# A change to a kernel

A Trainium2 kernel in raw Bass. Each change is traced through the code before it is run; then its result is given, and at the end why.

## The inputs

From the reference program:

~~~python
D_MODEL = 1024
BATCH = 1
SEQ = 256
DEPTH = 2
N_MIXERS = 2
DN_HEADS = 8
DN_HEAD_DIM = 128
DN_DIM = DN_HEADS * DN_HEAD_DIM
DN_CONV = 4
DN_CHUNK = 64
DN_IN = 4 * DN_DIM + 2 * DN_HEADS
MB_HEADS = 8
MB_HEAD_DIM = D_MODEL // MB_HEADS
MB_DIM = MB_HEADS * MB_HEAD_DIM
MB_BLOCK = 256
MB_TOPK = 3
MB_QCHUNK = 16
D_FF = 4 * D_MODEL
RMS_EPS = 1e-6
N_DN_LAYERS = (DEPTH + 1) // 2
N_MB_LAYERS = DEPTH // 2
DEPTH_2 = 1
CHUNK = 64
Q_BLOCK = 128
MEM_LEN = 256
HEAD_DIM = 64
BR_W = 512
N_BRANCH = 4
A_HEADS = BR_W // (2 * HEAD_DIM)
F_HEADS = BR_W // HEAD_DIM
CONV_W = BR_W
CONV_K = 31
SC_W = BR_W
SC_K = 3
IN_COLS = 3 * BR_W + (3 * BR_W + F_HEADS) + 2 * CONV_W + 3 * SC_W
X_HEADS = 4
X_HEAD_DIM = 128
X_W = X_HEADS * X_HEAD_DIM
D_FF_2 = 2816
FFN_K = 3
EPS = 1e-6
_drawn_inputs = setup_inputs
def setup_inputs(seed=0):
    out = dict(first_inputs(seed))
    for name, value in second_inputs(seed + 1).items():
        if name != "x":
            out[name + "_2"] = value
    return out
def setup_inputs(seed=0):
    import zlib
    import numpy as np
    out = dict(_drawn_inputs(seed))
    spreads = {}
    factors = {'dn_out_norm_g': 3.51,
     'b_fgt_2': 33.992,
     'lam_q1_2': 7.963,
     'lam_k1_2': 5.698,
     'lam_k2_2': 5.034,
     'diff_norm_2': 2.888,
     'b_glu_2': 8.0,
     'conv_dw_b_2': 4.078,
     'conv_ln_g_2': 2.929,
     'conv_ln_b_2': 8.0,
     'b_gate_2': 8.0,
     'ffn_dw_b_2': 3.634,
     'mlp_norm_g': 2.805}
    for name, (base, spread) in spreads.items():
        noise = np.random.default_rng([zlib.crc32(name.encode()), seed]).standard_normal(out[name].shape)
        drawn = base * np.exp(spread * noise) if base else spread * noise
        out[name] = __import__('jax').numpy.asarray(drawn.astype(out[name].dtype))
    for name, factor in factors.items():
        out[name] = (out[name] * factor).astype(out[name].dtype)
    return out
~~~

## The kernel

This version passes the check below. Parts that the changes do not touch are left out, as marked.

~~~python
from contextlib import ExitStack
import concourse.bass as bass
from concourse import mybir
F32 = mybir.dt.float32
F32R = mybir.dt.float32r
I32 = mybir.dt.int32
ALU = mybir.AluOpType
ACT = mybir.ActivationFunctionType
AX = mybir.AxisListType.X
P = 128
T = 256
NT = T // P
# ... lines 13 to 21 left out
    def __init__(self, sem, value, step=0):
        self.sem, self.value, self.step = sem, value, step
# ... lines 24 to 26 left out
class Signal:
    def __init__(self, sem):
        self.sem, self.count = sem, 0
    def next(self):
        self.count += 1
        return Mark(self.sem, self.count)
    def many(self, n):
        return [self.next() for _ in range(n)]
    def loop(self, iterations, n):
        out = [Mark(self.sem, self.count + k + 1, n) for k in range(n)]
        self.count += n * iterations
        return out
class Use:
    def __init__(self, bank, n, step=0):
        self.bank, self.n, self.step, self.ps = bank, n, step, bank.ps
        self.filled, self.freed = bank.filled, bank.freed
# ... lines 43 to 47 left out
        self.ps, self.filled, self.freed, self.count = ps, filled, freed, 0
    def use(self):
        self.count += 1
        return Use(self, self.count - 1)
# ... lines 52 to 57 left out
        self.sem, self.n = sem, 0
    def add(self, k):
        self.n += k
        return k
# ... lines 62 to 73 stand in the diff
class Norm:
    def __init__(self, act_tile, dve_before, dve_after, pool_tile, g, pe=None, act_parts=None, dve_parts=None,
                 parts=None, ready=None, pe_tile=None, act_part=None, dve_part=None, dve_half=None, hi=None):
# ... lines 77 to 90 left out
def build(nc, A, out):
    ctx = ExitStack()
    with ctx:
        def sb(name, shape, dt=F32, c=ctx):
            return c.enter_context(nc.sbuf_tensor(name, shape, dt))
        def sem(name):
            return ctx.enter_context(nc.semaphore(name))
# ... lines 98 to 100 left out
        xparts = sb("xparts", [P, 2, KT, T], F32R)
        xhi, xlo = xparts[:, 0], xparts[:, 1]
        hhi = sb("hhi", [P, 2, 2, T], F32R)
        hlo = sb("hlo", [P, 2, 2, T], F32R)
        h = sb("h", [P, NT, D])
        gain = sb("gain", [P, 2, D])
        smh, sml = (x.rearrange("p a b t -> p (a b t)").rearrange("p (k n) -> p k n", k=KT) for x in (hhi, hlo))
# ... lines 108 to 114 stand in the diff
        fmask = masks[:, 384:768]
        dn_lower = sb("dn_lower", [P, P])
        smo = sb("smo", [P, 64])
        sm = sb("sm", [P, 256])
        common = sb("common", [P, 9848])
        head_rows = sb("head_rows", [P, 512])
# ... lines 121 to 130 left out
        G, O = banks[:4], banks[4:]
# ... lines 132 to 144 left out
        norm_kinds = [[Signal(sem(f"{kind}_{what}")) for what in ("sums", "means", "roots")]
                      for kind in ("turned", "product", "in_place")]
# ... lines 147 to 159 left out
        def f32(ap):
            return ap.bitcast(F32)
# ... lines 162 to 165 left out
        def features(W, col, row=0):
# ... lines 167 to 169 left out
        def rows(W, row):
# ... lines 171 to 193 left out
        def split_hi(act, U, n=0, i=0):
# ... lines 195 to 202 left out
            nc.scalar.activation(whi[:, s, :], raw[:, r, :], ACT.Copy).then_inc(hi_ready, 1)
        def split_lo(dve, U, n=0, i=0):
# ... lines 205 to 209 left out
            nc.vector.tensor_tensor(wlo[:, s, :], raw[:, V % RAW, :], f32(whi[:, s, :]),
                                    ALU.subtract).then_inc(lo_ready, 1)
        first_in, first_hi, first_lo = sem("first_in"), Signal(sem("first_hi")).next(), Signal(sem("first_lo")).next()
# ... lines 213 to 221 left out
        def first_split_lo(dve, half):
# ... lines 223 to 226 left out
            nc.vector.tensor_tensor(wlo[:, 0, FIRST[half]], raw[:, 0, FIRST[half]], f32(whi[:, 0, FIRST[half]]),
                                    ALU.subtract).then_inc(lo_ready if half else first_lo.sem, 1)
        def first_product(pe, use, norm):
            wh, wl = wview(whi, 0, KT), wview(wlo, 0, KT)
            pe.wait_ge(use.freed, use.n)
            for half in range(2):
# ... lines 233 to 249 left out
                for f, k in tiles:
                    fs = slice(f * P, (f + 1) * P)
                    pe.matmul(use.ps[:, f * T:(f + 1) * T], wl[:, k, fs], xhi[:, k, :], start=False, stop=False,
                              skip_group_check=True)
# ... lines 254 to 260 left out
        def mm3(pe, o, shi, slo, mhi, mlo, first, last, begins_unit=False):
# ... lines 262 to 274 left out
        def narrow_copy(act, use, n):
            act.wait_ge(use.filled, use.n + 1)
            nc.scalar.activation(head_rows[0:n, 0:T], use.ps[0:n, 0:T], ACT.Copy).then_inc(use.freed, 1)
# ... lines 278 to 304 left out
        def gemm_features(pe, U, use, ahi, alo, n=0, i=0, kts=KT, wk0=0, begins=True, norm=None):
# ... lines 306 to 392 left out
        def tile_product(pe, U, tok, norm, t):
# ... lines 394 to 400 left out
            for half in range(2):
                pe.wait_ge(norm.hi[2 * t + half].sem, norm.hi[2 * t + half].value)
                for k in range(4 * half, 4 * half + 4):
                    ins = pe.matmul(o, xhi[:, k, ts], wh[:, k, :], start=(t == 0 and k == 0), stop=False,
                                    skip_group_check=True)
# ... lines 406 to 408 left out
            for half in range(2):
                part = norm.parts[2 * t + half]
                pe.wait_ge(part.freed, part.n + 1)
                for k in range(4 * half, 4 * half + 4):
                    ins = pe.matmul(o, xlo[:, k, ts], wh[:, k, :], start=False, stop=(t == 1 and k == KT - 1),
                                    skip_group_check=True)
            if t == 1:
                ins.then_inc(tok.filled, 1)
        def act_tokens(act, tok):
            act.wait_ge(tok.filled, tok.n + 1)
            nc.scalar.activation(tok_rows, tok.ps[:, :], ACT.Copy).then_inc(tok.freed, 1)
# ... lines 420 to 437 left out
        def gemm_tokens(pe, U, use, ahi, alo, between=None):
# ... lines 439 to 470 left out
        def gemm_rows_by_tile(pe, Us, uses, operands, ready, first=False, between=None, late=None):
# ... lines 472 to 541 left out
        def constants_built(eng):
            eng.wait_ge(consts_built, 1)
        trio = [common[:, 1536 * p_:1536 * (p_ + 1)] for p_ in range(2)]
# ... lines 545 to 551 stand in the diff
        norm_x = common[:, 0:2048].rearrange("p (t n) -> p t n", t=2)
        hid_r = common[:, 2048:3072].rearrange("p (b n) -> p b n", b=2)
        hid_q = common[:, 3072:4096].rearrange("p (b n) -> p b n", b=2)
# ... lines 555 to 562 left out
        def load_gain(pool, g, units=0):
            if g < len(gains):
# ... lines 565 to 568 left out
                pool.dma_start(gain[:, g % 2, :], gains[g].broadcast_to((P, D))).then_inc(gain_in[g % 2], 16)
# ... lines 570 to 595 left out
        gain_spread = Signal(sem("gain_spread")).many(2)
        def transposed_norm(src, g_ap, src_ready, dst_hi, dst_lo, spread=None):
# ... lines 598 to 638 left out
            def act_part(act, q):
                act.wait_ge(uses[q].filled, uses[q].n + 1)
                nc.scalar.activation(part(dst_hi, q), ps4(q), ACT.Copy).then_inc(hi[q].sem, 1)
# ... lines 642 to 727 left out
        def act_hand_over(act, norm, last, kv=None):
# ... lines 729 to 739 left out
        def dve_hand_over(dve, add, norm, last, kv=None):
# ... lines 741 to 792 left out
        def mlp(up, down, norm):
# ... lines 794 to 833 left out
            def pe_f(pe):
# ... lines 835 to 851 left out
            def act_f(act):
# ... lines 853 to 864 left out
            def dve_f(dve):
# ... lines 866 to 884 left out
        yb = chains_of(common[:, 2048:4096])
        xi = chains_of(common[:, 4096:6144])
        bm = chains_of(common[:, 6144:8192])
        dk = [common[:, 8192 + 512 * p_:8704 + 512 * p_].rearrange("p (h n) -> p h n", h=4) for p_ in range(2)]
# ... lines 889 to 895 stand in the diff
        qs = [vb[g][0] for g in range(2)]
        on = [[kd[g], st[g]] for g in range(2)]
        trash = [[at[2 * g], vb[g][1]] for g in range(2)]
        yt = [common[:, 6144 + 1024 * g:7168 + 1024 * g] for g in range(2)]
        LEVELS = 6
        HALF_ROWS = [slice(0, 64), slice(64, P)]
# ... lines 902 to 910 left out
        nbk, nbek, kdec = (sm[:, 208 + 16 * j:224 + 16 * j].rearrange("p (t n) -> p t n", t=2) for j in range(3))
        sso, fo = (smo[:, 16 * j:16 * j + 16].rearrange("p (t n) -> p t n", t=2) for j in range(2))
        msn = smo[:, 32:64]
        def deltanet_in(norm):
            W = A["dn_w_in"][0]
# ... lines 916 to 922 left out
            first_tap, silus = a2d.many(12), Signal(sem("dn_silu")).many(12)
            squares = Signal(sem("dn_square")).many(8)
            al, e1, e2, l1 = Signal(sem("dn_scalar_act")).many(4)
            z_d, u_d, g_d = Signal(sem("dn_scalar_dve")).many(3)
            roots = dict(zip((1, 0), Signal(sem("dn_root")).many(2)))
            gates_spread = Signal(sem("dn_gates_spread")).many(4)
            def pe_square_sums(pe, x):
# ... lines 930 to 933 left out
                for j in range(2):
                    for c in range(4):
                        ins = pe.matmul(use.ps[32 * c:32 * c + 32, T * j:T * j + T], ones[:, 0:32],
                                        sq[:, 8 * x + 2 * c + j, :], start=(j == 0), stop=(j == 1),
                                        skip_group_check=True)
                ins.then_inc(use.filled, 1)
            def act_square_sums(act, x):
                act.wait_ge(uss[x].filled, uss[x].n + 1)
                nc.scalar.activation(sum_rows[x], uss[x].ps[:, :], ACT.Copy).then_inc(uss[x].freed, 1)
# ... lines 943 to 949 left out
            def pe_in(pe):
                for u in range(12):
# ... lines 952 to 961 left out
                    elif u == 9:
# ... lines 963 to 965 left out
                        pe.matmul(ugc.ps[:, 0:16], upper[:, :], sm[:, 48:64], start=True, stop=True,
                                  skip_group_check=True)
                        pe.matmul(ugc.ps[:, 16:24], ones[:, :], sm[:, 48:56], start=False, stop=True,
                                  skip_group_check=True).then_inc(ugc.filled, 1)
# ... lines 970 to 982 left out
            def act_in(act):
                for u in range(12):
# ... lines 985 to 992 left out
                    for f in range(2):
                        ft = 2 * u + f
                        ins = nc.scalar.activation(qkv[:, ft, :], uses[u].ps[:, f * T:(f + 1) * T], ACT.Copy,
                                                   scale=convw[:, 3, ft:ft + 1])
# ... lines 997 to 999 left out
                    if u == 4:
# ... lines 1001 to 1003 left out
                        nc.scalar.activation(tmp[0], ba[:, :, 0:8], ACT.Exp, scale=-1.0).then_inc(e1.sem, 1)
                        act.wait_ge(z_d.sem, z_d.value)
                        nc.scalar.activation(tmp[2], tmp[2], ACT.Exp, scale=-1.0).then_inc(e2.sem, 1)
# ... lines 1007 to 1009 left out
                    if u >= 8:
# ... lines 1011 to 1013 left out
                        for hd in range(4):
                            n = 4 * (c // 2) + hd
                            ins = nc.scalar.activation(dgu[c][:, hd, :], upper[:, :], ACT.Copy,
                                                       scale=gg[:, c % 2, n:n + 1])
# ... lines 1018 to 1083 left out
            return Part(pe=pe_in, act=act_in, dve=dve_in, pool=pool_in, uc=(una, ugc, roots, gates_spread),
                        act_copy=lambda act: finish_unit(act, 11))
# ... lines 1086 to 1090 left out
        def deltanet_chains(proj):
            B = G + O
            una, ugc, roots, gates_spread = proj.uc
            CH = [(c // 2, c % 2) for c in range(4)]
            z = [z_block(0, B[6]), z_block(1, B[7])]
            uD, uRB, uG, uKQ = [], [], [], []
            for c in range(4):
                a, b, k = (B[0], B[1], B[2]) if c % 2 == 0 else (B[4], B[5], B[3])
                uD.append(a.use())
# ... lines 1100 to 1105 stand in the diff
            uU0, uS, uO0 = ([B[3 * g + j].use() for g in range(2)] for j in range(3))
            uKS, uQS, uU1 = ([B[3 * g + j].use() for g in range(2)] for j in range(3))
            uO1 = [B[3 * g].use() for g in range(2)]
            uY = [[B[n].use() for n in pair] for pair in ((1, 2), (0, 3))]
            z += [z_block(2, B[6]), z_block(3, B[7])]
            moved, cleared = Signal(sem("dn_block_moved")).many(4), Signal(sem("dn_block_cleared")).many(4)
            blocks_turned = Signal(sem("dn_blocks_turned"))
            turned = [blocks_turned.many(4) for s in range(5)]
            nbk_d = Signal(sem("dn_nbk")).next()
            egc_a, kl_a = Signal(sem("dn_decay")).many(2)
# ... lines 1116 to 1121 stand in the diff
            o_ss, o_ms, o_rt = (Signal(sem(n_)).many(2) for n_ in ("dn_o_squares", "dn_o_means", "dn_o_roots"))
            on_d = [Signal(sem(f"dn_on{g}")).many(2) for g in range(2)]
            y_hi, y_lo = ([Signal(sem(f"dn_y_{w}{g}")).many(2) for g in range(2)] for w in ("hi", "lo"))
            q_d = Signal(sem("dn_qs")).many(2)
            def blk(use, hd):
                return use.ps[:, hd * P:(hd + 1) * P]
            def flat(ap):
                return ap.rearrange("p h n -> p (h n)")
# ... lines 1130 to 1136 left out
            def free(pe, use):
                if use.n:
                    pe.wait_ge(use.freed, use.n)
            def four(pe, use, lhs, rhs):
                free(pe, use)
                for hd in range(4):
                    ins = pe.matmul(blk(use, hd), lhs(hd), rhs(hd), start=(hd == 0), stop=(hd == 3),
                                    skip_group_check=True)
                ins.then_inc(use.filled, 1)
# ... lines 1146 to 1170 left out
            def pe_decays(pe, c):
                pe.wait_ge(gates_spread[c].sem, gates_spread[c].value)
                free(pe, uD[c])
                pe.matmul(uD[c].ps[:, :], lowerk, flat(dgu[c]), start=True, stop=True).then_inc(uD[c].filled, 1)
            def pe_gram(pe, c):
                g, t = CH[c]
                four(pe, uG[c], lambda hd: kt_(g, hd, t), lambda hd: kt_(g, hd, t))
            def pe_cross(pe, c):
                g, t = CH[c]
# ... lines 1180 to 1187 stand in the diff
                pe_gram(pe, 0)
# ... lines 1189 to 1194 stand in the diff
                pe_decays(pe, 3)
                pe_z(pe, 0, 4, 7)
                pe_keys(pe, 1)
# ... lines 1198 to 1282 left out
            def pe_f(pe):
# ... lines 1284 to 1286 left out
            def act_exp(act, c):
                act.wait_ge(uD[c].filled, uD[c].n + 1)
                if c >= 2:
                    act.wait_ge(uG[c - 2].freed, uG[c - 2].n + 1)
# ... lines 1291 to 1301 stand in the diff
            def act_turned(act, c, use):
                act.wait_ge(use.filled, use.n + 1)
                nc.scalar.activation(flat(xi_[c]), use.ps[:, 0:256], ACT.Copy).then_inc(use.freed, 1)
            def act_move_block(act, c):
                rows = HALF_ROWS[1]
                nc.scalar.activation(xt[c][rows, :, rows], xt[c][rows, :, 0:64], ACT.Copy).then_inc(moved[c].sem, 1)
            def act_clear_block(act, c):
                rows = HALF_ROWS[1]
                act.wait_ge(moved[c].sem, moved[c].value)
                nc.scalar.activation(xt[c][rows, :, 0:64], bc3(ident[rows, 0:64], 4), ACT.Copy)\
                    .then_inc(cleared[c].sem, 1)
# ... lines 1313 to 1320 stand in the diff
                act_keys(act, 2)
                act_exp(act, 3)
                act_keys(act, 3)
                nc.scalar.activation(kdec[:, 0, :], kdec[:, 0, :], ACT.Exp).then_inc(kl_a.sem, 1)
                act_ident(act, 2)
                act_z(act, z[0], 0, ACT.Copy)
                act_ident(act, 3)
                act_z(act, z[1], 1, ACT.Copy)
            def act_levels(act):
                for s in range(6):
                    for c in range(4):
                        use = lv[s][c][0]
                        act.wait_ge(use.filled, use.n + 1)
                        rows = slice(0, P) if s < 5 else HALF_ROWS[1]
                        nc.scalar.activation(flat(yb_[c])[rows], use.ps[rows, 0:256], ACT.Copy).then_inc(use.freed, 1)
# ... lines 1336 to 1348 left out
            def act_copy(act, dst, use):
                act.wait_ge(use.filled, use.n + 1)
                nc.scalar.activation(flat(dst), use.ps[:, :], ACT.Copy).then_inc(use.freed, 1)
            def act_output_squares(act, g, t):
                for hd in range(4):
                    n = 4 * g + hd
                    ins = nc.scalar.activation(trash[g][t][:, hd, :], on[g][t][:, hd, :], ACT.Square,
                                               scale=rq[:, t, n:n + 1], accum_out=sso[:, t, n:n + 1])
                return ins
            def act_output(act):
                act.wait_ge(kdec_d.sem, kdec_d.value)
                act.wait_ge(rq_d.sem, rq_d.value)
                for g in range(2):
                    act.wait_ge(uK[g].filled, uK[g].n + 1)
                    for hd in range(4):
                        n = 4 * g + hd
                        ins = nc.scalar.activation(kd[g][:, hd, :], blk(uK[g], hd), ACT.Copy,
                                                   scale=kdec[:, 0, n:n + 1])
# ... lines 1367 to 1383 left out
                for g in range(2):
                    for pr in range(2):
                        act.wait_ge(uY[g][pr].freed, uY[g][pr].n + 1)
                        nc.scalar.activation(parts[g][pr][0], ytmp(g, pr), ACT.Copy).then_inc(y_hi[g][pr].sem, 1)
# ... lines 1388 to 1390 left out
            def act_f(act):
# ... lines 1392 to 1398 left out
            def link(dve, ins):
                ins.then_inc(dve_self.sem, dve_self.add(1))
                dve.wait_ge(dve_self.sem, dve_self.n)
# ... lines 1402 to 1407 stand in the diff
                nc.vector.tensor_tensor(nbek, nbk, egc, ALU.mult).then_inc(dve_self.sem, dve_self.add(1))
            def dve_matrices(dve, c):
                g, t = CH[c]
# ... lines 1411 to 1422 left out
            def dve_first(dve, c):
                dve.wait_ge(uG[c].freed, uG[c].n + 1)
                dve.wait_ge(uRB[c].filled, uRB[c].n + 1)
                nc.vector.tensor_tensor(flat(bm[c]), uRB[c].ps[:, :], flat(bm[c]), ALU.mult)\
                    .then_inc(uRB[c].freed, 1)
                dve.wait_ge(uRB[c].freed, uRB[c].n + 1)
# ... lines 1429 to 1435 left out
            def dve_turn(dve, s, c):
                nc.vector.transpose(flat(xi_[c]).rearrange("p (h n) -> p h n", h=4), xt[c][:, :, 0:64])\
                    .then_inc(turned[s][c].sem, 1)
# ... lines 1439 to 1444 stand in the diff
                dve_matrices(dve, 2)
                dve_matrices(dve, 3)
# ... lines 1447 to 1539 left out
            def dve_f(dve):
# ... lines 1541 to 1553 left out
            return Part(pe=pe_f, act=act_f, dve=dve_f, pool=pool_f, on_d=on_d[0], y=y_lo, parts=parts[0] + parts[1],
                        pe_turn=pool_first)
        def rows_gemm(W, operands, ready, inner=None):
# ... lines 1557 to 1560 left out
            def pe_f(pe):
# ... lines 1562 to 1568 left out
            def act_f(act):
# ... lines 1570 to 1575 left out
            def dve_f(dve):
# ... lines 1577 to 1585 left out
        def block_of(W, c0, bank, dst=None, tokens=False, scale=1.0, row=0):
# ... lines 1587 to 1592 left out
        def block_copy(act, b):
            act.wait_ge(b.use.filled, b.use.n + 1)
            nc.scalar.activation(b.dst, b.use.ps[:, :], ACT.Copy, scale=b.scale).then_inc(b.use.freed, 1)
# ... lines 1596 to 1604 left out
        def attend(e, q_use, k_use, v_use, q, k, v, n_lane, kind, slopes=None, ydst=None,
# ... lines 1606 to 1724 left out
            def pe_values(pe, lanes=range(n_lane)):
                if v_use:
                    pe.wait_ge(v_use.freed, v_use.n + 1)
                for n, x in enumerate(t_lanes):
# ... lines 1729 to 1764 left out
                    else:
                        ins = pe.matmul(o[:, P:2 * P], v(x, 1), buf[x][:, 256:384], start=False, stop=True,
                                        skip_group_check=True)
# ... lines 1768 to 1770 left out
            if kind != "diff":
                def act_y(act, pairs_=range(len(uv))):
                    for n in pairs_:
                        u = uv[n]
                        act.wait_ge(u.filled, u.n + 1)
                        nc.scalar.activation(ydst(0, n), u.ps[:, 0:w], ACT.Copy).then_inc(y_hi[n].sem, 1)
# ... lines 1777 to 1821 left out
            def act_y2(act):
                act.wait_ge(uy.filled, uy.n + 1)
                nc.scalar.activation(ydst(0, 0), uy.ps[:, :], ACT.Copy, scale=diff_g8).then_inc(y_hi[0].sem, 1)
                nc.scalar.activation(mx[:, 44:45], ra[:, 0:1], ACT.Copy).then_inc(y_hi[1].sem, 1)
            def dve_y2(dve):
                dve.wait_ge(y_hi[1].sem, y_hi[1].value)
                nc.vector.scalar_tensor_tensor(ydst(1, 0), uy.ps[:, :], diff_g8, f32(ydst(0, 0)),
                                                       ALU.mult, ALU.subtract).then_inc(uy.freed, 1)
# ... lines 1830 to 1868 left out
        def moba(norm, WO):
            W = A["mb_w_in"][0]
# ... lines 1871 to 1891 left out
            def pe_f(pe):
# ... lines 1893 to 1902 left out
            def act_f(act):
# ... lines 1904 to 1917 left out
            def dve_f(dve):
# ... lines 1919 to 1928 left out
                split_lo(dve, us[2])
            return Part(pe=pe_f, act=act_f, dve=dve_f, acc=acc, last=us[3], ready=ready)
        c_col = sm[:, 0:16]
# ... lines 1932 to 1938 stand in the diff
            def pe_f(pe):
                wait_parts(pe, norm)
                pe.wait_ge(sm_lo2.sem, sm_lo2.value)
                if un.n:
                    pe.wait_ge(un.freed, un.n)
                narrow_product(pe, un)
            def pe_turn(pe):
                narrow_turn(pe, un, ug, 8)
            def act_copy(act):
                narrow_copy(act, un, 8)
            def pe_cum(pe):
                pe.wait_ge(f_d.sem, f_d.value)
                if uc.n:
                    pe.wait_ge(uc.freed, uc.n)
                pe.matmul(uc.ps[:, 0:8], upper[:, :], lf[:, 0:8], start=True, stop=True, skip_group_check=True)
                pe.matmul(uc.ps[:, 8:16], ones[:, :], lf[:, 0:8], start=True, stop=False, skip_group_check=True)
                pe.matmul(uc.ps[:, 8:16], upper[:, :], lf[:, 8:16], start=False, stop=True,
                                  skip_group_check=True).then_inc(uc.filled, 1)
            def act_f(act):
# ... lines 1958 to 1960 left out
                nc.scalar.activation(lt[1], lt[1], ACT.Exp, scale=-1.0).then_inc(a1.sem, 1)
                act.wait_ge(u_d.sem, u_d.value)
                nc.scalar.activation(lt[3], lt[2], ACT.Ln).then_inc(l1.sem, 1)
            def dve_f(dve):
# ... lines 1965 to 1975 left out
                dve.wait_ge(ug.filled, ug.n + 1)
                t2 = lambda a: a.rearrange("p (t n) -> p t n", t=2)
                nc.vector.tensor_tensor(t2(lt[0]), t2(ug.ps[:, 0:16]), bc3(bfgt, 2), ALU.add)\
                    .then_inc(ug.freed, 1)
                dve.wait_ge(ug.freed, ug.n + 1)
# ... lines 1981 to 1987 left out
                link(nc.vector.tensor_tensor(lt[1], lt[1], lf, ALU.subtract))
                link(nc.vector.tensor_tensor(lt[0], lt[0], lt[1], ALU.subtract))
                dve.wait_ge(l1.sem, l1.value)
# ... lines 1991 to 1998 stand in the diff
            WG, WB = A["w_gate_2"][0], A["w_branch_2"][0].rearrange("n k d -> (n k) d")
            WO = A["w_out_2"][0]
# ... lines 2001 to 2005 left out
            CONV, SHORT, TRIO, MIX = 0, 4, 10, 22
# ... lines 2007 to 2020 left out
            ys_d, ys_h, ys_lo = (Signal(sem(n_)).next() for n_ in ("short_f32", "short_hi", "short_lo"))
# ... lines 2022 to 2052 left out
            def dve_short_lo(dve):
                dve.wait_ge(ys_h.sem, ys_h.value)
                nc.vector.tensor_tensor(blo[:, 12:16, :].rearrange("p f t -> p (f t)"), sbb,
                                        f32(bhi[:, 12:16, :].rearrange("p f t -> p (f t)")),
                                        ALU.subtract).then_inc(ys_lo.sem, 1)
# ... lines 2058 to 2081 left out
            scores_at = [TRIO + 2 + 3 * n for n in range(4)]
# ... lines 2083 to 2088 left out
            u_ready = Signal(sem("conv_u_ready")).many(2)
            def dve_taps(dve, n):
                if n == 0:
                    dve.wait_ge(u_ready[1].sem, u_ready[1].value)
                for j, f in taps[quota[n]:quota[n + 1]]:
# ... lines 2094 to 2097 left out
                        ins = nc.vector.tensor_scalar(conv_y[:, f, :], src, dw_w[:, j, f:f + 1],
                                                      dw_b[:, f:f + 1], ALU.mult, ALU.add)
                    else:
# ... lines 2101 to 2120 stand in the diff
            macc = [common[:, 7288:7800]] + [common[:, 1024 + 512 * j:1536 + 512 * j] for j in range(1, 4)]
            heads, acc, gate_uses, ln = [], [], {}, []
# ... lines 2123 to 2171 left out
            um, uvv, ur = ln
            sq_a = a2t.next()
            r_p = Signal(sem("conv_root")).next()
            r_d, n_d, s_a, y_lo = (Signal(sem(n_)).next()
# ... lines 2176 to 2195 left out
            def pe_var(pe):
# ... lines 2197 to 2199 left out
                for t in range(NT):
                    for f in range(4):
                        ins = pe.matmul(uvv.ps[:, t:t + 1], sqv[:, f, t * P:(t + 1) * P], ones[:, 0:1],
                                        start=(t == 0 and f == 0), stop=(t == 1 and f == 3),
                                        skip_group_check=True)
# ... lines 2205 to 2218 left out
            def pe_spread(pe):
                pe.wait_ge(r_d.sem, r_d.value)
                if ur.n:
                    pe.wait_ge(ur.freed, ur.n)
                pe.matmul(ur.ps[:, 0:T], ones[:, :], roots, start=True, stop=True).then_inc(ur.filled, 1)
            def dve_norm(dve):
                dve.wait_ge(ur.filled, ur.n + 1)
                for f in range(4):
                    ins = nc.vector.tensor_tensor(conv_y[:, f, :], conv_y[:, f, :], ur.ps[:, 0:T], ALU.mult)
                ins.then_inc(ur.freed, 1)
            def act_silu(act):
                act.wait_ge(ur.freed, ur.n + 1)
                for f in range(4):
                    ins = nc.scalar.activation(conv_y[:, f, :], conv_y[:, f, :], ACT.Silu,
                                               scale=ln_g[:, f:f + 1], bias=ln_b[:, f:f + 1])
                ins.then_inc(act_self.sem, act_self.add(1))
                act.wait_ge(act_self.sem, act_self.n)
                nc.scalar.activation(bhi[:, 8:12, :], conv_y, ACT.Copy).then_inc(s_a.sem, 1)
# ... lines 2237 to 2274 left out
            def pe_f(pe):
                for e, b in enumerate(S):
# ... lines 2277 to 2293 left out
                    if e == CONV:
                        gates0.pe(pe)
                    elif e == CONV + 1:
# ... lines 2297 to 2302 stand in the diff
                        pe_mean(pe)
                    elif e == LN + 2:
                        pe_var(pe)
                    elif e == LN + 4:
                        pe_spread(pe)
                gemm_rows_by_tile(pe, last_rows, acc, [(hhi[:, p_], hlo[:, p_]) for p_ in range(2)],
                                  [[x.done] for x in lo_m[2:]])
            def act_f(act):
                for e, b in enumerate(S):
# ... lines 2312 to 2324 left out
                    elif e in gate_at:
                        act_gate(act, e)
                    elif e < MIX and b.dst is not None:
                        block_copy(act, b)
                    if e == CONV:
# ... lines 2330 to 2335 stand in the diff
                        act_square(act)
                    if e in branch_at and branch_at[e][1]:
                        j = branch_at[e][0]
                        act.wait_ge(prods[j][2].sem, prods[j][2].value)
                        nc.scalar.activation(hhi[:, j % 2].rearrange("p k n -> p (k n)"), macc[j], ACT.Copy)\
                            .then_inc(hi_m[j].sem, 1)
                split_hi(act, last_rows[0])
            def dve_f(dve):
                for e, b in enumerate(S):
# ... lines 2345 to 2359 left out
                    elif SHORT + 4 <= e < TRIO:
                        dve_short_product(dve, e - SHORT - 4)
                    elif e in branch_at:
                        dve_branches(dve, e)
                    if e == CONV + 2:
# ... lines 2365 to 2375 stand in the diff
                        dve_root_diag(dve)
                    if e in branch_at and branch_at[e][1]:
                        j = branch_at[e][0]
                        dve.wait_ge(hi_m[j].sem, hi_m[j].value)
                        nc.vector.tensor_tensor(hlo[:, j % 2].rearrange("p k n -> p (k n)"), macc[j],
                                                f32(hhi[:, j % 2].rearrange("p k n -> p (k n)")),
                                                ALU.subtract).then_inc(lo_m[j].sem, 1)
# ... lines 2383 to 2395 left out
        def memory_block(j, norm):
            xm = bhi[:, 8:16, :], blo[:, 8:16, :]
            b = block_of(A["w_xkv_2"][0], 256 * j, O[j % 2], tokens=j >= 2)
            def pe_f(pe):
                wait_parts(pe, norm)
                block_product(pe, b, *xm)
            def act_f(act):
                act.wait_ge(b.use.filled, b.use.n + 1)
                dst = xk[:, 2 * j:2 * j + 2, :] if j < 2 else xv[:, :, 256 * (j - 2):256 * (j - 1)]
                nc.scalar.activation(dst, two(b.use.ps[:, :]), ACT.Copy).then_inc(b.use.freed, 1)
            return Part(pe=pe_f, act=act_f, last=b.use, y=b.U)
        def cross_attention(norm, kv):
            W = A["w_xq_2"][0]
# ... lines 2409 to 2419 left out
            def pe_f(pe):
# ... lines 2421 to 2431 left out
            def act_f(act):
# ... lines 2433 to 2443 left out
            def dve_f(dve):
# ... lines 2445 to 2455 left out
        def conv_mlp(norm):
            W, WD = A["w_up_2"][0], A["w_down_2"][0]
# ... lines 2458 to 2523 left out
            def dve_block(dve, b, i):
# ... lines 2525 to 2528 left out
                nc.vector.tensor_tensor(hlo[:, b.p].rearrange("p k n -> p (k n)"), prod[b.p],
                                                    f32(hhi[:, b.p].rearrange("p k n -> p (k n)")),
                                                    ALU.subtract).then_inc(b.lo.sem, 1)
# ... lines 2532 to 2935 left out
        def _(pool):
            def build(ins):
                ins.then_inc(pool_self.sem, pool_self.add(1))
            def settled():
                pool.wait_ge(pool_self.sem, pool_self.n)
# ... lines 2941 to 2947 left out
            select(ident[:, :], ALU.not_equal, 1.0, 0, [[-1, P]], 1)
            settled()
            pool.sem_inc(consts_built, 1)
            build(nc.gpsimd.memset(f32(hhi[:, :, :, :]), 0.0))
            build(nc.gpsimd.memset(f32(hlo[:, :, :, :]), 0.0))
            settled()
# ... lines 2954 to 2960 stand in the diff
            halves = []
            for l in range(LEVELS):
# ... lines 2963 to 2965 left out
                build(nc.gpsimd.memset(view, 1.0))
            select(upper[:, :], ALU.is_ge, 0.0, 0, [[1, P]], -1)
            select(dn_lower[:, :], ALU.is_gt, 0.0, 0, [[-1, P]], 1)
            settled()
            for s_, view in halves:
                select(view, ALU.is_ge, 0.0, 0, [[-2 * s_, P // (2 * s_)], [0, s_]], 1)
            settled()
# ... lines 2973 to 2978 stand in the diff
            settled()
            pool.sem_inc(tables_built, 1)
            chains_dn.pe_turn(pool)
# ... lines 2982 to 3022 left out
~~~

## The check

Each version is built for the chip and then run in the instruction-level simulator with its race detector on. The run must end, and the outputs must be finite and agree with the reference within bounds. A version can fail by a data race, a semaphore race, a deadlock, NaN or inf, wrong values, a read of memory that it has not written, or a refusal by the build. The simulator fills memory that was never written with NaN and refuses most reads of bytes that still belong to an earlier tile.

## Change 1, to the kernel above

~~~diff
--- before.py
+++ after.py
@@ -62,12 +62,12 @@
 class Part:
     def __init__(self, pe=None, act=None, dve=None, pool=None, acc=None, ready=None, parts=None,
                  uba=None, uss=None, squares=None, on_d=None, y=None, pe_cum=None, dve_cum=None,
-                 uc=None, last=None, pe_turn=None, act_copy=None, ahead=None):
+                 uc=None, last=None, pe_turn=None, act_copy=None, ahead=None, rows=None):
         self.pe, self.act, self.dve, self.pool = pe, act, dve, pool
         self.acc, self.ready, self.parts = acc, ready, parts
         self.uba, self.uss, self.squares, self.on_d, self.y = uba, uss, squares, on_d, y
         self.pe_cum, self.dve_cum, self.uc, self.last = pe_cum, dve_cum, uc, last
-        self.pe_turn, self.act_copy, self.ahead = pe_turn, act_copy, ahead
+        self.pe_turn, self.act_copy, self.ahead, self.rows = pe_turn, act_copy, ahead, rows
 class Block:
     def __init__(self, U, use=None, dst=None, tokens=False, scale=1.0, uses=None):
         self.U, self.use, self.dst, self.tokens, self.scale, self.uses = U, use, dst, tokens, scale, uses
@@ -108,7 +108,9 @@
         smr = sb("smr", [P, KT, 16])
         ident = sb("ident", [P, P])
         ones = sb("ones", [P, P])
-        nones = sb("nones", [P, P])
+        row_of = sb("row_of", [P, 16])
+        staged_rows = sb("staged_rows", [P, 2, 64])
+        row_parts = sb("row_parts", [P, 2 * P], F32R)
         upper = sb("upper", [P, P])
         masks = sb("masks", [P, 768])
         amask = masks[:, 0:384]
@@ -545,7 +547,7 @@
         lanes = [common[:, 3072 + 384 * x:3072 + 384 * (x + 1)] for x in range(4)]
         conv_u = common[:, 4608:4608 + 4 * 286].rearrange("p (f t) -> p f t", f=4)
         conv_y = common[:, 5752:5752 + 1024].rearrange("p (f t) -> p f t", f=4)
-        diag_f = common[:, 6776:6776 + 1024].rearrange("p (b t) -> p b t", b=8)
+        gate_rows = hhi.rearrange("p a k n -> p (a k n)").rearrange("p (r n) -> p r n", r=8)
         xk = common[:, 7800:7800 + 1024].rearrange("p (f t) -> p f t", f=4)
         xv = common[:, 8824:8824 + 1024].rearrange("p (t n) -> p t n", t=2)
         tok_rows = common[:, 5632:6144]
@@ -889,7 +891,8 @@
         xt = [v.rearrange("p (h n) -> p h n", h=4) for v in (common[:, 9216:9728], dn_x[:, :])] + dk
         at = [v.rearrange("p (h n) -> p h n", h=4) for v in (extra[:, 6240:6752], extra[:, 6752:7264],
                                                              head_rows[:, :], masks[:, 0:512])]
-        dgu, dgb = bm, xi
+        dgu = bm
+        key_select = [v.rearrange("p a k n -> p (a k n)").rearrange("p (r n) -> p r n", r=8) for v in (hhi, hlo)]
         vb = [[(yb, xi)[g][t] for t in range(2)] for g in range(2)]
         kd, st = ([(yb, xi)[g][2 + j] for g in range(2)] for j in range(2))
         uu = [[bm[2 * g + t] for t in range(2)] for g in range(2)]
@@ -1100,6 +1103,8 @@
                 uG.append(b.use())
                 uKQ.append(k.use())
                 uRB.append(k.use())
+                if c == 1:
+                    uT = B[4].use()
             lv = [[(B[2 * c].use(), B[2 * c + 1].use(), B[2 * c].use() if s == 4 else None) for c in range(4)]
                   for s in range(6)]
             uK, uV = [B[0].use(), B[3].use()], [[B[3 * g + 1 + t].use() for t in range(2)] for g in range(2)]
@@ -1116,6 +1121,7 @@
             kdec_d = Signal(sem("dn_decay_dve")).next()
             rq_d = Signal(sem("dn_query_roots")).next()
             keys_spread = Signal(sem("dn_keys_spread")).many(4)
+            keys_staged, keys_hi = (Signal(sem(n_)).next() for n_ in ("dn_keys_staged", "dn_keys_hi"))
             ident_in = Signal(sem("dn_ident_in")).many(4)
             b_done = Signal(sem("dn_b_done")).many(4)
             z_silu = Signal(sem("dn_z_silu")).next()
@@ -1180,8 +1186,12 @@
                 four(pe, uKQ[c], lambda hd: kt_(g, hd, t), lambda hd: qt_(g, hd, t))
             def pe_keys(pe, c):
                 pe.wait_ge(keys_spread[c].sem, keys_spread[c].value)
-                free(pe, uRB[c])
-                pe.matmul(uRB[c].ps[:, :], ones[:, :], flat(dgb[c]), start=True, stop=True).then_inc(uRB[c].filled, 1)
+                pe.wait_ge(uT.freed, uT.n + 1)
+                four(pe, uRB[c], lambda hd: key_select[CH[c][1]][0:48, 4 * CH[c][0] + hd, :], lambda hd: row_parts[0:48, 0:P])
+            def pe_key_rows(pe):
+                pe.wait_ge(keys_staged.sem, keys_staged.value)
+                free(pe, uT)
+                pe.transpose(uT.ps[0:48, 0:P], staged_rows[:, 0, 0:48], ident[:, :]).then_inc(uT.filled, 1)
             def pe_setup(pe):
                 pe_decays(pe, 0)
                 pe_decays(pe, 1)
@@ -1189,6 +1199,7 @@
                 pe_cross(pe, 0)
                 pe_gram(pe, 1)
                 pe_cross(pe, 1)
+                pe_key_rows(pe)
                 pe_decays(pe, 2)
                 pe_z(pe, 0, 0, 4)
                 pe_keys(pe, 0)
@@ -1291,11 +1302,12 @@
                 nc.scalar.activation(flat(dk[c % 2]), uD[c].ps[:, :], ACT.Exp).then_inc(uD[c].freed, 1)
             def act_keys(act, c):
                 g, t = CH[c]
-                act.wait_ge(nbk_d.sem, nbk_d.value)
-                for hd in range(4):
-                    n = 4 * g + hd
-                    ins = nc.scalar.activation(dgb[c][:, hd, :], ident[:, :], ACT.Copy, scale=nbk[:, t, n:n + 1])
-                ins.then_inc(keys_spread[c].sem, 1)
+                n = 8 * t + 4 * g
+                nc.scalar.activation(key_select[t][0:48, 4 * g:4 * g + 4, :], row_of[0:48, n:n + 4].unsqueeze(2).broadcast_to((48, 4, P)),
+                                     ACT.Copy).then_inc(keys_spread[c].sem, 1)
+            def act_key_rows(act):
+                act.wait_ge(uT.filled, uT.n + 1)
+                nc.scalar.activation(row_parts[0:48, 0:P], uT.ps[0:48, 0:P], ACT.Copy).then_inc(keys_hi.sem, 1)
             def act_ident(act, c):
                 act.wait_ge(uG[c].freed, uG[c].n + 1)
                 nc.scalar.activation(xt[c][:, :, 0:64], bc3(block_ident, 4), ACT.Copy).then_inc(ident_in[c].sem, 1)
@@ -1313,8 +1325,10 @@
             def act_setup(act):
                 act_exp(act, 0)
                 act_exp(act, 1)
+                act.wait_ge(nbk_d.sem, nbk_d.value)
                 act_keys(act, 0)
                 act_keys(act, 1)
+                act_key_rows(act)
                 act.wait_ge(ugc.freed, ugc.n + 1)
                 nc.scalar.activation(egc, gcum, ACT.Exp).then_inc(egc_a.sem, 1)
                 act_exp(act, 2)
@@ -1402,6 +1416,15 @@
             def dve_scales(dve):
                 dve.wait_ge(roots[1].sem, roots[1].value)
                 nc.vector.scalar_tensor_tensor(nbk, beta, -1.0, rk, ALU.mult, ALU.mult).then_inc(nbk_d.sem, 1)
+                dve.wait_ge(nbk_d.sem, nbk_d.value)
+                for place in (0, 32):
+                    ins = nc.vector.tensor_copy(staged_rows[:, 0, place:place + 16],
+                                                nbk.rearrange("p t n -> p (t n)"))
+                ins.then_inc(keys_staged.sem, 1)
+            def dve_key_rows(dve):
+                dve.wait_ge(keys_hi.sem, keys_hi.value)
+                nc.vector.tensor_tensor(row_parts[32:48, 0:P], uT.ps[32:48, 0:P], f32(row_parts[32:48, 0:P]),
+                                        ALU.subtract).then_inc(uT.freed, 1)
             def dve_decays(dve):
                 dve.wait_ge(nbk_d.sem, nbk_d.value)
                 dve.wait_ge(egc_a.sem, egc_a.value)
@@ -1439,6 +1462,7 @@
             def dve_setup(dve):
                 dve_scales(dve)
                 dve_matrices(dve, 0)
+                dve_key_rows(dve)
                 dve_matrices(dve, 1)
                 dve_first(dve, 0)
                 dve_first(dve, 1)
@@ -1932,7 +1956,9 @@
         lf = sm[:, 16:32]
         lt = [sm[:, 32 + 16 * j:48 + 16 * j] for j in range(4)]
         def forget_gates(norm):
-            un, ug, uc = O[0].use(), O[0].use(), O[1].use()
+            un, ug, uc, ur = O[0].use(), O[0].use(), O[1].use(), O[2].use()
+            rows_staged, rows_hi, row_select = (Signal(sem(n_)).next() for n_ in
+                                                ("gate_rows_staged", "gate_rows_hi", "gate_row_select"))
             l_d, d_, u_d = d2a.many(3)
             l_a, a1, l1 = a2d.many(3)
             f_d = d2t.next()
@@ -1991,8 +2017,30 @@
                 nc.vector.tensor_tensor(lf, lt[0], lt[3], ALU.subtract).then_inc(f_d.sem, 1)
             def dve_cum(dve):
                 dve.wait_ge(uc.filled, uc.n + 1)
+                for place in (0, 32):
+                    ins = nc.vector.tensor_copy(staged_rows[:, :, place:place + 8],
+                                                uc.ps[:, 0:16].rearrange("p (t n) -> p t n", t=2))
+                ins.then_inc(rows_staged.sem, 1)
                 nc.vector.tensor_copy(c_col, uc.ps[:, 0:16]).then_inc(uc.freed, 1)
-            return Part(pe=pe_f, act=act_f, dve=dve_f, pe_cum=pe_cum, dve_cum=dve_cum, uc=uc, pe_turn=pe_turn,
+            def pe_rows(pe):
+                pe.wait_ge(rows_staged.sem, rows_staged.value)
+                if ur.n:
+                    pe.wait_ge(ur.freed, ur.n)
+                for t in range(NT):
+                    ins = pe.transpose(ur.ps[0:64, t * P:(t + 1) * P], staged_rows[:, t, :], ident[:, :])
+                ins.then_inc(ur.filled, 1)
+            def act_rows(act):
+                act.wait_ge(ur.filled, ur.n + 1)
+                nc.scalar.activation(row_parts[0:64, :], ur.ps[0:64, 0:T], ACT.Copy, scale=-1.0).then_inc(rows_hi.sem, 1)
+            def dve_rows(dve):
+                dve.wait_ge(rows_hi.sem, rows_hi.value)
+                nc.vector.scalar_tensor_tensor(row_parts[32:64, :], ur.ps[32:64, 0:T], -1.0,
+                                               f32(row_parts[32:64, :]), ALU.mult, ALU.subtract)\
+                    .then_inc(ur.freed, 1)
+            def act_select(act):
+                nc.scalar.activation(gate_rows[0:48], row_of[0:48, 0:8].unsqueeze(2).broadcast_to((48, 8, P)),
+                                     ACT.Copy).then_inc(row_select.sem, 1)
+            return Part(rows=(pe_rows, act_rows, dve_rows, act_select, ur, row_select), pe=pe_f, act=act_f, dve=dve_f, pe_cum=pe_cum, dve_cum=dve_cum, uc=uc, pe_turn=pe_turn,
                         act_copy=act_copy)
         def block2(norm, gates0):
             W = A["w_in_2"][0]
@@ -2101,20 +2149,12 @@
                         ins = nc.vector.scalar_tensor_tensor(conv_y[:, f, :], src, dw_w[:, j, f:f + 1],
                                                              conv_y[:, f, :], ALU.mult, ALU.add)
                     ins.then_inc(tap_done.sem, 1)
-            diag_done = Signal(sem("diag_done")).many(2)
-            def dve_diag(dve, m):
-                dve.wait_ge(gates0.uc.freed, gates0.uc.n + 1)
-                for x in range(4):
-                    for t in range(NT):
-                        c = 8 * t + 4 * m + x
-                        ins = nc.vector.tensor_scalar(diag_f[:, 2 * x + t, :], ident[:, :], c_col[:, c:c + 1],
-                                                      None, ALU.mult)
-                ins.then_inc(diag_done[m].sem, 1)
             def gate_scores(pe, o, x, t, m):
                 if x == 0 and t == 0:
-                    pe.wait_ge(diag_done[m].sem, diag_done[m].value)
-                rhs = diag_f[:, 2 * x:2 * x + 1 + t, :].rearrange("p b n -> p (b n)")
-                return pe.matmul(o, nones[:, :], rhs, start=False, stop=True, skip_group_check=True)
+                    pe.wait_ge(gates0.rows[5].sem, gates0.rows[5].value)
+                    pe.wait_ge(gates0.rows[4].freed, gates0.rows[4].n + 1)
+                return pe.matmul(o, gate_rows[0:48, 4 * m + x, :], row_parts[0:48, 0:P * (t + 1)], start=False, stop=True,
+                                 skip_group_check=True)
             added = Signal(sem("branch_added"))
             prods, hi_m, lo_m = [added.many(1) for j in range(4)], [], []
             sg = [[common[:, 0:512], common[:, 512:1024]], [common[:, 1024:1536], common[:, 6776:7288]]]
@@ -2297,6 +2337,8 @@
                         gates0.pe_turn(pe)
                     elif e == SHORT:
                         gates0.pe_cum(pe)
+                    elif e == SHORT + 3:
+                        gates0.rows[0](pe)
                     for a in heads:
                         attention_pe(pe, a, e)
                     if e == LN:
@@ -2330,6 +2372,10 @@
                         gates0.act_copy(act)
                     elif e == CONV + 2:
                         gates0.act(act)
+                    elif e == SHORT + 4:
+                        gates0.rows[1](act)
+                    elif e == TRIO + 4:
+                        gates0.rows[3](act)
                     if e == TRIO + 1:
                         act_short_hi(act)
                     if e == LN + 2:
@@ -2365,11 +2411,10 @@
                         gates0.dve(dve)
                     elif e == SHORT + 2:
                         gates0.dve_cum(dve)
+                    elif e == SHORT + 5:
+                        gates0.rows[2](dve)
                     if SHORT <= e < LN - 1:
                         dve_taps(dve, e - SHORT)
-                    for m in range(2):
-                        if e == scores_at[2 + m] - 1:
-                            dve_diag(dve, m)
                     if e == LN + 1:
                         dve_centre(dve)
                     elif e == LN + 3:
@@ -2954,7 +2999,7 @@
             pool.sem_inc(narrow_padded, 1)
             for t in range(NT):
                 norm_dn.pool_tile(pool, t)
-            for ap, v in ((nones[:, :], -1.0), (upper[:, :], 1.0), (dn_lower[:, :], 1.0),
+            for ap, v in ((staged_rows[:, :, :], 0.0), (upper[:, :], 1.0), (dn_lower[:, :], 1.0),
                           (wide_levels, 0.0)):
                 build(nc.gpsimd.memset(ap, v))
             settled()
@@ -2973,6 +3018,7 @@
             for s_, view in halves:
                 select(view, ALU.is_ge, 0.0, s_ - 1, [[2 * s_, P // (2 * s_)], [0, s_]], -1)
             settled()
+            build(nc.gpsimd.tensor_tensor(row_of[0:48, :], ident[0:48, 0:16], ident[0:48, 32:48], ALU.add))
             for rows in HALF_ROWS:
                 build(nc.gpsimd.tensor_copy(levels[rows], wide_levels[rows, :, rows]))
                 build(nc.gpsimd.tensor_copy(block_ident[rows], ident[rows, rows]))
~~~

### Trace

1. The diff, hunk by hunk.
 - `Part` gains `rows`.
 - `nones` goes; `row_of` [128,16], `staged_rows` [128,2,64] and `row_parts` [128,256] F32R come.
 - `diag_f` goes; `gate_rows` is `hhi` seen as [128,8,128].
 - `dgb = xi` goes; `key_select` is `hhi` and `hlo` in the same view.
 - `uT = B[4].use()` is inserted at c == 1; semaphores `dn_keys_staged` and `dn_keys_hi` appear.
 - `pe_keys` becomes four selecting matmuls; `pe_key_rows` transposes into bank B[4].
 - `act_keys`, `act_key_rows`, `dve_scales` and `dve_key_rows` follow, with new places in the setup lists.
 - `forget_gates` gains `ur = O[2].use()`, three semaphores and the row stages; `dve_diag` and `diag_done` go, and `gate_scores` reads rows.
 - Pool clears `staged_rows` in place of `nones` and builds `row_of`.

2. Table contents. `row_of[0:48] = ident[0:48,0:16] + ident[0:48,32:48]`, so entry (k,n) is 1 for k = n or k = n+32. For n = 0 the ones are at rows 0 and 32, for n = 15 at 15 and 47; rows 16 to 31 are zero. All operands are SBUF and start at partition 0, which GpSimd may use. `ident` was settled earlier, and `settled()` stands between this build and `pool.sem_inc(tables_built, 1)`. The table is complete when that signal rises.

3. Do the consumers see `tables_built` first? In `act_in` ACT reads `upper` for `dgu` from u = 8, and PE reads it at u = 9. `upper` is finished in the same Pool stretch, whose only printed signal is `tables_built`. The wait lines are left out, but reads of `upper` need such a wait, and `act_keys` comes later on ACT. For DVE, `nbk` is written into `staged_rows` columns 0:16 and 32:48 after `roots[1]`; Pool cleared all columns before `upper` was selected. No direct DVE wait on `tables_built` is printed. Columns 16:32 come from Pool's memset, so PE's transpose of 0:48 finds no unwritten byte.

4. Key arithmetic. The old product gave `nbk[j]` for column n = 4g+hd of tile t on every output row. Now the transpose puts flat column 8t+4g+hd of `nbk` on partitions n and n+32. ACT writes rounded values to rows 0:48. DVE replaces rows 32:48 by the PSUM value minus the rounded one. For c = 0 the selectors are `row_of[:,0:4]` in `hhi` slots 0:4; for c = 1, columns 8:12 in `hlo` slots 0:4; for c = 3, g = 1, t = 1, columns 12:16 in `hlo` slots 4:8. `pe_keys` reads `key_select[t]` slot 4g+hd, the same place. The [48,128] stationary and [48,128] moving operands are both F32R and add high plus residue. `four` starts only at hd = 0; the four outputs are disjoint columns of one bank, the arrangement the Trainium skill's PSUM page permits, since later blocks find cleared bits. The values match.

5. Bank B[4]. Call `uD[1]` use b. Then `uT` is b+1 and `uD[3]` b+2. PE issues `pe_decays(1)`, `pe_key_rows`, then `pe_decays(3)`: the same order. `uT` waits freed ≥ b+1, which ACT's `act_exp(1)` gives. DVE's subtraction then raises freed to b+2, which `pe_keys` and `pe_decays(3)` wait for. ACT's read of `uT` signals `keys_hi` before DVE reads it, so there is no bank collision, and no two increments compete for one value.

6. Can these stages lock? ACT: exp 0, exp 1, wait `nbk_d`, keys 0, keys 1, wait `uT.filled`. PE needs grams and crosses 0 and 1 and then `keys_staged`, from the first DVE function. DVE does matrices 0, whose named inputs precede the transpose on PE and exp 0 on ACT, then waits `keys_hi`. ACT's later `egc` and exp 2 are needed by `dve_decays` and matrices 2, which follow. The middle of `dve_matrices` is left out, but its chunk 0 call already preceded those. No cycle appears.

7. Does writing `hhi`/`hlo` hit the narrow weights `smh`/`sml`? ACT waits `nbk_d` before `act_keys(0)`. `nbk` multiplies `beta`, a product of the narrow projection, so PE has finished reading those weights. Keys 2 writes `hhi` slots 4:8 while PE may read 0:4: disjoint bytes. Later writers of these buffers follow the chain output, which depends on `uRB`. Removing `dgb` also leaves `xi` with one user less; its next writer, `dve_turn`, follows `dve_first`.

8. Gate rows. DVE copies cumulative sums to columns 0:8 and 32:40 of both tiles. Columns 8:16 and 40:48 of tile 0 still hold old `nbk`. Do these leak? Selectors use `row_of[:,0:8]`, zero on partitions 8:16 and 40:48; the old values are finite, so they contribute zero. Tile 1 has Pool's zeros there. ACT writes rounded -c on 64 rows, and DVE writes -c minus the rounded value on 32:64. For m = 1, x = 3, row 7 is selected, and for t = 1 columns 0:256 hold both tiles, as the old 8t+4m+x index did. The -1 of `nones` is now in the scale.

9. Order in block 2: PE sums e = 4, DVE stages e = 6, PE transposes e = 7, ACT rounds e = 8, DVE subtracts e = 9, ACT selects e = 14. Gated scores, by the removed `scores_at[2+m]`, are at 18 and 21. Each wait looks back to an earlier position. `gates0.rows[4]` is `ur` and `[5]` is `row_select`, as built. `uc.freed` still follows all three reads on DVE. `c_col` is written by DVE before `dve_rows`, so the new `ur.freed` wait also covers it; the Trainium skill calls the Vector queue strict FIFO, and the `uc.freed` increment remains.

10. Does anything overwrite `hhi` between 14 and 21? The printed writer is the branch copy to `hhi[:, j % 2]`, gated by `prods[j][2]`. `macc[1:]` and `sg` lie in common 0:2560, the `trio` area, so branches belong after the heads, from MIX = 22. The lines giving `branch_at` are left out. The earlier reader, the second narrow product, ended before `act_copy` at CONV.

11. `ur` takes O[2] before block 2's own uses but is executed at e = 7. If a block at e < 7 used O[2], PE would wait out of order. `uc` in O[1] at e = 4 has the same form, yet the bank choices of these blocks are left out. SBUF grows by 64+512+1024-512 = 1088 bytes per partition; the total cannot be formed. Semaphores grow by four net.

12. No printed line gives a fault. The riskiest accesses are the `hhi` reuse, closed for the keys by `nbk_d` through `beta`, and the O[2] place of `ur`, whose neighbours are hidden. The forecast is that the version passes, with the remaining risk in a bank order or a hidden user of `hhi`.

Verdict before the run: it passes the check (chance of passing: 77 in 100).

### Result

The version failed with a data race.

~~~text
PsumBankConflict: PSUM bank conflict (core 0): PE WRITE(bank5) and the earlier PE WRITE(bank5) both use PSUM bank 5, partitions 0-31, and nothing orders them: the earlier instruction is PE instruction #5262 and engine PE is only synchronized with PE instructions through #5228. PSUM collision: two Tensor Engine matmuls from different row tiles (stationary operands at SBUF partitions 64 and 0, tiling mode 64x128) write the same PSUM bank quadrant (partitions 0-127 and 0-127) without ordering. The PE array runs different row tiles of one tiling mode concurrently; on trn2 this is NRT error 1004 (PSUM_COLLISION) at 4 or more fp32 columns per matmul and silently wrong sums at 1-2 columns.
Prior Instruction I-9586 :  PE Matmult out=[dt.float32@bank5_set+128:[[512, 128], [1, 256]]] in=[dt.float32@common_set+630784:[[9848, 64], [1, 256]], dt.float32@common_set+630400:[[9848, 64], [1, 128]]] start_tensor_calc=False stop_tensor_calc=False tile_size=(64, 128) tile_position=(64, 0) 
Current Instruction I-9597 :  PE Matmult out=[dt.float32@bank5_set:[[512, 128], [1, 128]]] in=[dt.float32r@row_parts_set:[[256, 48], [1, 128]], dt.float32r@hhi_set+128:[[1024, 48], [1, 128]]] start_tensor_calc=False stop_tensor_calc=True tile_size=(64, 128) tile_position=(0, 0) 
~~~

## Trying a fix

PE instruction #5262 reads 64 partitions from partition 64 and writes `bank5_set+128`, 256 columns. The current matmul reads `row_parts` and `hhi` on 48 partitions from 0 and writes 128 columns at `bank5_set`. Both run in mode 64x128, as row tiles 64 and 0, and meet in the bank quadrants. Disjoint or equal columns do not matter. The change set this off in `gate_scores`: `nones[:, :]` and `diag_f` spanned 128 rows, while `0:48` selects a 64-row tile. The repair must make every gate product a 128-row matmul, because lanes start at both 0 and 64 and moving the rows would only shift the clash. The added rows need finite values: zero selectors from `row_of` and zeros in `row_parts[64:128]`. `pe_keys` also has 48 rows, but its printed bank neighbours appear to use full rows, so it stays.

~~~diff
--- before.py
+++ after.py
@@ -2039,5 +2039,5 @@
                     .then_inc(ur.freed, 1)
             def act_select(act):
-                nc.scalar.activation(gate_rows[0:48], row_of[0:48, 0:8].unsqueeze(2).broadcast_to((48, 8, P)),
+                nc.scalar.activation(gate_rows[:, :, :], row_of[:, 0:8].unsqueeze(2).broadcast_to((P, 8, P)),
                                      ACT.Copy).then_inc(row_select.sem, 1)
             return Part(rows=(pe_rows, act_rows, dve_rows, act_select, ur, row_select), pe=pe_f, act=act_f, dve=dve_f, pe_cum=pe_cum, dve_cum=dve_cum, uc=uc, pe_turn=pe_turn,
@@ -2154,5 +2154,5 @@
                     pe.wait_ge(gates0.rows[5].sem, gates0.rows[5].value)
                     pe.wait_ge(gates0.rows[4].freed, gates0.rows[4].n + 1)
-                return pe.matmul(o, gate_rows[0:48, 4 * m + x, :], row_parts[0:48, 0:P * (t + 1)], start=False, stop=True,
+                return pe.matmul(o, gate_rows[:, 4 * m + x, :], row_parts[:, 0:P * (t + 1)], start=False, stop=True,
                                  skip_group_check=True)
             added = Signal(sem("branch_added"))
@@ -3000,5 +3000,6 @@
             for t in range(NT):
                 norm_dn.pool_tile(pool, t)
-            for ap, v in ((staged_rows[:, :, :], 0.0), (upper[:, :], 1.0), (dn_lower[:, :], 1.0),
+            for ap, v in ((staged_rows[:, :, :], 0.0), (f32(row_parts[64:P, :]), 0.0),
+                          (upper[:, :], 1.0), (dn_lower[:, :], 1.0),
                           (wide_levels, 0.0)):
                 build(nc.gpsimd.memset(ap, v))
@@ -3019,5 +3020,5 @@
                 select(view, ALU.is_ge, 0.0, s_ - 1, [[2 * s_, P // (2 * s_)], [0, s_]], -1)
             settled()
-            build(nc.gpsimd.tensor_tensor(row_of[0:48, :], ident[0:48, 0:16], ident[0:48, 32:48], ALU.add))
+            build(nc.gpsimd.tensor_tensor(row_of[:, :], ident[:, 0:16], ident[:, 32:48], ALU.add))
             for rows in HALF_ROWS:
                 build(nc.gpsimd.tensor_copy(levels[rows], wide_levels[rows, :, rows]))
~~~

The gate product returns to the 128-row form that the passing kernel had in the same place, so it no longer shares a tiling mode with the lane scores. Rows 48 to 127 of the selector are zero, and `row_parts` is defined on all 128, so no NaN enters. No SBUF or semaphore is added. The wider `hhi` write keeps its order. Left over are hidden users of `hhi` late in block 2 and faults that this one hid. Chance of passing: 80 in 100.

The patched version failed with a data race.

~~~text
RaceCondition: Serialization hazard (Pool instruction with Q7 core 4 writing SBUF partitions 64-79 then Pool instruction with Q7 core 0 writing SBUF partitions 64-79): the earlier instruction is Pool instruction #14 and engine Pool is only synchronized with Pool instructions through #12 when the current instruction issues; two Q7 cores both reading, or both writing, the same 16 SBUF partitions at the same time can corrupt data and hang the Pool engine (seen on trn2 hardware). Make the Pool engine wait for the earlier instruction's completion before it issues the current one.
Earlier instruction:
I-12287 :  PL Memset out=[dt.float32@staged_rows_set:[[128, 128], [1, 128]]] mode=Const constant=0  update:S[pool_self]++1
Current instruction:
I-12288 :  PL Memset out=[dt.float32@row_parts_set+16384:[[256, 64], [1, 256]]] mode=Const constant=0  update:S[pool_self]++1
~~~

### A second try, on top of the first

The run stops at Pool instruction #14, so it neither confirms nor refutes the first cause; the patch fell short in its Pool lines. Q7 cores are counted from an operand's start partition. The memset of `staged_rows` starts at 0, so core 4 writes partitions 64-79. The added memset `row_parts[64:P, :]` starts at 64, so core 0 writes them, with no `settled()` between. Pool is synchronized only through #12. Clearing all of `row_parts` from partition 0 gives both memsets the same cores. The same slip stands at `row_of[:, :]`, widened by the first try: its core 4 handles 64-79, and the following copies for `HALF_ROWS[1]` start at 64, without a wait. A `settled()` after that build closes it. With `0:48` only cores 0 to 2 worked, on partitions below 48.

~~~diff
--- before.py
+++ after.py
@@ -3000,5 +3000,5 @@
             for t in range(NT):
                 norm_dn.pool_tile(pool, t)
-            for ap, v in ((staged_rows[:, :, :], 0.0), (f32(row_parts[64:P, :]), 0.0),
+            for ap, v in ((staged_rows[:, :, :], 0.0), (f32(row_parts[:, :]), 0.0),
                           (upper[:, :], 1.0), (dn_lower[:, :], 1.0),
                           (wide_levels, 0.0)):
@@ -3021,4 +3021,5 @@
             settled()
             build(nc.gpsimd.tensor_tensor(row_of[:, :], ident[:, 0:16], ident[:, 32:48], ALU.add))
+            settled()
             for rows in HALF_ROWS:
                 build(nc.gpsimd.tensor_copy(levels[rows], wide_levels[rows, :, rows]))
~~~

Both adjacent memsets now start at partition 0, and the half-row copies wait for `row_of`. The full clear of `row_parts` comes before `tables_built`, while ACT first writes it after `act_keys` has read `row_of`, built later on Pool, so that order should hold. The extra wait counts only increments already issued and cannot lock. The gate products keep 128 rows. What remains is a hidden user of `hhi`, or a later fault not yet reached. Chance of passing: 80 in 100.

The patched version passed the check.

The pass confirms the cause: with 128-row gate products the collision report is gone, and no `hhi` or other fault showed. No chip ran the patched version. The patch cures the fault and gives up the 48-row gate products and some Pool overlap; the key products keep 48 rows. "The repair must make" is too strong: ordering the writes would also do. "lanes start at both 0 and 64" guesses at left-out lines; the message shows 64. The `settled()` after `row_of` was not tested alone. The second try says that the run stopped at Pool instruction #14, but #14 is the earlier memset; the report came at the memset after it.

## Why change 1 failed

The first rule comes from the message and the Trainium skill's PSUM page: different row tiles of one tiling mode may not write one bank × quadrant unordered. Before the change the full-height `nones[:, :]` product was no second row tile of that mode. The page measured error 1004 for such writes at 4 or more columns, so a chip could be harmed.

The second fault came with the first try. In change 1 the Pool memsets whose ranges are printed all started at partition 0.

The trace in hindsight. No step visited the row tile of the new score product. Step 8 checked the values of `gate_scores` and step 9 its waits; both treated the fall from 128 to 48 contraction rows as arithmetic only. Step 4 did not work out a row tile for the key product's [48,128] operands either, but its four matmuls all start at partition 0 with the same height, and the patched version passed with them unchanged. Step 12's "No printed line gives a fault" rested on the missed row tile, and the verdict that the version passes was false. Step 10 also gives a false range: `macc[3]` is common 2560:3072 and one buffer of `sg` is 6776:7288, so they do not all lie in 0:2560. That slip played no part in either report.

The printed code gave the lead. `start=False` in `gate_scores` says that another matmul has already written the same bank, and `HEAD_DIM = 64` makes two heads fill 128 partitions, so an odd lane's operands likely start at partition 64. `gate_scores` waits only at x = 0 and t = 0, and on other engines' work.

Step 12 ranked the `hhi` reuse and the O[2] place of `ur` as riskiest; no report concerned either, and the patched version keeps both. The counts of 1088 bytes and four semaphores hold.

To carry over. When a change lowers the contraction rows of a matmul that adds into a bank other matmuls write, work out the row tile (start partition and height) of each writer. Two different row tiles of one tiling mode that write one bank × quadrant need ordering even at disjoint columns. When a repair widens or splits Pool operands, compare their start partitions too.
